# A change to a kernel

A Trainium2 kernel in raw Bass for eight cores. Each change is traced through the code before it is run; then its result is given, and at the end why.

## The inputs

From the reference program:

~~~python
D_MODEL = 1024
BATCH = 32
SEQ = 256
DEPTH = 2
DEC_BATCH = 8
DEC_SEQ = 4096
PAST_LEN = 256
GRID_W = 64
N_EVEN = (DEPTH + 1) // 2
N_ODD = DEPTH // 2
EPS = 1e-6
MLA_HEADS = 4
Q_LORA = 256
KV_LORA = 128
QK_NOPE = 128
QK_ROPE = 64
V_DIM = 128
MLA_WIDTH = MLA_HEADS * V_DIM
ROPE_THETA = 10000.0
Q_BLOCK = 128
POOL_WINDOWS = (2, 4, 8, 16)
POOL_GROUP = 128
POOL_WIDTH = len(POOL_WINDOWS) * POOL_GROUP
MIX_WIDTH_AB = MLA_WIDTH + POOL_WIDTH
SPLITS_AB = (Q_LORA, Q_LORA + KV_LORA, Q_LORA + KV_LORA + QK_ROPE,
             Q_LORA + KV_LORA + QK_ROPE + MLA_WIDTH,
             Q_LORA + KV_LORA + QK_ROPE + MLA_WIDTH + POOL_WIDTH)
IN_AB = Q_LORA + KV_LORA + QK_ROPE + MLA_WIDTH + 2 * POOL_WIDTH
CHUNK = 128
SGU_GROUPS = 4
C_WIDTH = D_MODEL
SGU_GROUP_DIM = C_WIDTH // SGU_GROUPS
IN_C = 3 * C_WIDTH
def setup_inputs(seed: int = 0) -> dict:
    key = jax.random.key(seed)
    ks = jax.random.split(key, 32)
    f32 = jnp.float32
    def nrm(k, shape, s=1.0):
        return jax.random.normal(k, shape, f32) * s
    def gain(k, shape):
        return 1.0 + 0.02 * jax.random.normal(k, shape, f32)
    D = D_MODEL
    return {
        "x_prompt": nrm(ks[0], (BATCH, SEQ, D)),
        "x_sample": nrm(ks[1], (DEC_BATCH, DEC_SEQ, D)),
        "cache_ckv": nrm(ks[2], (DEC_BATCH, N_EVEN, PAST_LEN, KV_LORA)),
        "cache_kpe": nrm(ks[3], (DEC_BATCH, N_EVEN, PAST_LEN, QK_ROPE)),
        "c": nrm(ks[4], (DEC_BATCH, D)),
        "c_ctx": nrm(ks[5], (D,)),
        "w_ada": nrm(ks[6], (DEPTH, D, 3 * D), 0.5 * D ** -0.5),
        "b_ada": nrm(ks[7], (DEPTH, 3 * D), 0.01),
        "norm_pre": gain(ks[8], (DEPTH, D)),
        "norm_post": gain(ks[9], (DEPTH, D)),
        "w_in_ap": nrm(ks[10], (N_EVEN, D, IN_AB), D ** -0.5),
        "q_norm": gain(ks[11], (N_EVEN, Q_LORA)),
        "w_uq": nrm(ks[12], (N_EVEN, Q_LORA, MLA_HEADS * (QK_NOPE + QK_ROPE)), Q_LORA ** -0.5),
        "kv_norm": gain(ks[13], (N_EVEN, KV_LORA)),
        "w_ukv": nrm(ks[14], (N_EVEN, KV_LORA, MLA_HEADS * (QK_NOPE + V_DIM)), KV_LORA ** -0.5),
        "w_pool": nrm(ks[15], (N_EVEN, len(POOL_WINDOWS), POOL_GROUP, POOL_GROUP), POOL_GROUP ** -0.5),
        "pool_scale": gain(ks[16], (N_EVEN, POOL_WIDTH)),
        "w_out_ap": nrm(ks[17], (N_EVEN, MIX_WIDTH_AB, D), MIX_WIDTH_AB ** -0.5),
        "w_in_c": nrm(ks[18], (N_ODD, D, IN_C), D ** -0.5),
        "sgu_ln_g": gain(ks[19], (N_ODD, C_WIDTH)),
        "sgu_ln_b": nrm(ks[20], (N_ODD, C_WIDTH), 0.01),
        "w_s": nrm(ks[21], (N_ODD, SGU_GROUPS, CHUNK, CHUNK), CHUNK ** -0.5),
        "b_s": gain(ks[22], (N_ODD, SGU_GROUPS, CHUNK)),
        "w_out_c": nrm(ks[23], (N_ODD, C_WIDTH, D), C_WIDTH ** -0.5),
    }
~~~

## The kernel

This version passes the check below. Parts that the changes do not touch are left out, as marked.

~~~python
import math
from contextlib import ExitStack
import numpy as np
import concourse.bass as bass
import concourse.mybir as mybir
from concourse.bass_utils import run_bass_kernel_spmd
F32 = mybir.dt.float32
BF16 = mybir.dt.bfloat16
AF = mybir.ActivationFunctionType
ALU = mybir.AluOpType
D = 1024
NCORES = 8
S_T = 4096
P_SEQ = 4
P_T = 256
PAST = 256
EPS = 1e-6
SM_SCALE = 192.0 ** -0.5
POOL_W = (2, 4, 8, 16)
QL0, KV0, KPE0, GA0, PI0, GB0 = 0, 256, 384, 448, 960, 1472
N_SB = S_T // 512
N_BLOCKS = N_SB + P_SEQ * P_T // 512
N_CACHED = (S_T + PAST) // 128
N_KEYS = N_CACHED + P_SEQ * P_T // 128
ARENA, ARENA_END = 16512, 229344
def block(b):
    sample = b < N_SB
    return dict(b=b, sample=sample, j=0 if sample else 1, key0=4 * b if sample else N_CACHED + 4 * (b - N_SB))
def make_plan():
# ... lines 30 to 33 left out
    def stage(k, adds=None, slot=False, **kw):
        if slot:
            sl = rot[0] % 4
            rot[0] += 1
            kw.update(sl=sl, sn=n["s%d" % sl])
            adds = dict(adds or {}, **{"s%d" % sl: 1})
        plan.append(dict(n, k=k, **kw))
        for name, by in (adds or {}).items():
            n[name] += by
        return plan[-1]
    def spots(k, last):
        return [(s["sl"], s["sn"] + 1) for s in plan if s["k"] == k][-last:]
    def norm1(b):
        stage("norm1", {"rs": 1, "sq": 4, "xn": 4}, **block(b))
    def trans1(b):
        for p in range(2):
            stage("trans1", {"t": 1}, slot=True, p=p, **block(b))
    def pooled(b, u_sl, sb_sl):
        for p in range(2):
            stage("pool", {"p": 1}, slot=True, p=p, u_sl=u_sl[2 * b:2 * b + 3], g_sl=sb_sl[2 * b:2 * b + 2], **block(b))
    stage("setup")
    rot[0] = 2
    stage("ada0", {"ada": 16}, slot=True)
    norm1(0)
    stage("ada0row", slot=True)
    stage("ada0fin", slot=True)
    trans1(0)
    u_sl, sb_sl = [], []
    for b in range(N_BLOCKS):
        B = block(b)
        stage("prefetch1", **B)
        t_sl = spots("trans1", 2)
        for p in range(2):
            stage("k", {"rs": 1, "sq": 4, "kd": 1}, slot=True, p=p, t_sl=t_sl, **B)
        if b == 0:
            stage("foldq", slot=True)
            for p in range(4):
                stage("foldu", slot=True, p=p)
        for p in range(2):
            stage("u", {"u": 1}, slot=True, p=p, fold_sl=spots("foldu", 4), **B)
        u_sl = spots("u", 2 * N_BLOCKS)
        if b + 1 < N_BLOCKS:
            norm1(b + 1)
        for p in range(2):
            stage("gate", {"g": 1}, slot=True, p=p, p_sl=(), **B)
        stage("qt", {"qt": 1}, slot=True, **B)
        if b == 0:
            stage("cache", slot=True)
# ... lines 82 to 97 left out
    def scores(f):
        if f < len(flat):
            i, u, jk = flat[f]
            sl = f % 2
            stage("s", {"s%d" % sl: 1}, i=i, jk=jk, sl=sl, sn=n["s%d" % sl], first=jk == 0 and u["hp"] == 0 and u["seq"] == 0,
                  **{k: u[k] for k in ("b", "sample", "hp", "seq", "key0")})
    def tail(f):
        for k, i, u, h, fin in later.pop(f, []):
            stage(k, {"m": 1}, i=i, h=h, **u)
            if fin:
                stage("store2", {"tail": 1}, **u)
                if u["b"] + 2 < N_BLOCKS:
                    stage("load2", **block(u["b"] + 2))
# ... lines 111 to 117 left out
        sl = f % 2
# ... lines 119 to 140 left out
    def out1(b, t):
        stage("a", {"rs": 1, "sq": 1, "a": 1}, slot=True, t=t, **block(b))
        return plan[-1]
    def out2(s):
        stage("a2", {"rs": 1, "sq": 1, "a2": 1}, psl=s["sl"], psn=s["sn"], prs=s["rs"], t=s["t"], **block(s["b"]))
        return plan[-1]
    def out3(s):
        stage("a3", {"a3": 1}, prs=s["rs"], t=s["t"], **block(s["b"]))
    def fin1(b, t):
        stage("d", {"rs": 1, "sq": 1, "d": 1}, slot=True, t=t, **block(b))
        return plan[-1]
    def fin2(s):
        stage("d2", {"d2": 1}, psl=s["sl"], psn=s["sn"], prs=s["rs"], t=s["t"], **block(s["b"]))
    def trans3(b):
        for p in range(2):
            stage("trans3", {"h": 1}, slot=True, p=p, **block(b))
    def vals(b, t):
        stage("v", {"rs": 1, "v": 1}, slot=True, t=t, t_sl=spots("trans3", 2), **block(b))
        return plan[-1]
    def vnorm(s):
        stage("vn", {"vn": 1}, prs=s["rs"], t=s["t"], pv=s["v"], **block(s["b"]))
    def ug(b, c):
        stage("ug", {"ug": 1}, slot=True, c=c, **block(b))
    def sv(b, c):
        stage("sv", {"sv": 1}, slot=True, c=c, **block(b))
# ... lines 166 to 231 left out
def build_program():
    nc = bass.Bass("TRN2", target_bir_lowering=False)
    def din(name, shape):
        return nc.dram_tensor(name, list(shape), F32, kind="ExternalInput").ap()
    def dout(name, shape):
        return nc.dram_tensor(name, list(shape), F32, kind="ExternalOutput").ap()
    xs = din("xs", [S_T, D])
    xp = din("xp", [P_SEQ * P_T, D])
    cckv = din("cckv", [PAST, 128])
    ckpe = din("ckpe", [PAST, 64])
    condT = din("condT", [128, 8, 2])
    w_ada0 = din("w_ada0", [D, 2 * D])
    w_ada1 = din("w_ada1", [32, 128, D])
    b_ada0 = din("b_ada0", [128, 2, 8])
    b_ada1 = din("b_ada1", [128, 4, 8])
    npre_c = din("npre_c", [128, 2, 8])
    npost_c = din("npost_c", [128, 2, 8])
    w_k = din("w_k", [D, 448])
    w_g = din("w_g", [D, D])
    w_piT = din("w_piT", [128, 4, D])
    w_pool = din("w_pool", [128, 4, 128])
    pscale = din("pscale", [1, 512])
    qnorm_c = din("qnorm_c", [128, 2])
    w_uqT = din("w_uqT", [128, 4, 256])
    w_ukT = din("w_ukT", [128, 4, 128])
    w_qpe = din("w_qpe", [128, 2, 4, 128])
    kvn = din("kvn", [1, 128])
# ... lines 259 to 261 left out
    ln_gc = din("ln_gc", [128, 8])
    ln_bc = din("ln_bc", [128, 8])
# ... lines 264 to 267 left out
    id2_d = din("id2", [128, 2])
# ... lines 269 to 275 left out
    q_d = nc.dram_tensor("q_d", [N_BLOCKS, 128, 6, 512], BF16, kind="Internal").ap()
    sa_d = nc.dram_tensor("sa_d", [N_BLOCKS, 128, 4, 512], F32, kind="Internal").ap()
    mix_d = nc.dram_tensor("mix_d", [N_BLOCKS, 128, 8, 512], BF16, kind="Internal").ap()
    gp_d = nc.dram_tensor("gp_d", [2, 2, D], F32, kind="Internal").ap()
    sc_d = nc.dram_tensor("sc_d", [2, D], F32, kind="Internal").ap()
    with ExitStack() as es:
        where = [ARENA]
        def at(name, shape, dt):
            size = int(np.prod(shape[1:])) * (4 if dt == F32 else 2)
            t = nc.alloc_sbuf_tensor_at("sb_" + name, list(shape), dt, offset=where[0])
            where[0] += -(-size // 32) * 32
            return t
# ... lines 288 to 290 left out
        kvn_bc = at("kvn_bc", [128, 128], F32)
        scT = at("scT", [128, 8, 2], F32)
        condc = at("condc", [128, 8, 2], F32)
        badac0 = at("badac0", [128, 2, 8], F32)
        badac1 = at("badac1", [128, 4, 8], F32)
        nprec = at("nprec", [128, 2, 8], F32)
        npostc = at("npostc", [128, 2, 8], F32)
        qnc = at("qnc", [128, 2], F32)
        lngc = at("lngc", [128, 8], F32)
        lnbc = at("lnbc", [128, 8], F32)
        mod0 = at("mod0", [128, 2, 8, 2], F32)
        mod1 = at("mod1", [128, 4, 8, 2], F32)
        Gc = [at("Gc%d" % l, [128, 8, 2], F32) for l in range(2)]
        Sc = [mod0[:, 0], mod1[:, 1]]
        gPc = at("gPc", [128, 2, 2, 8], F32)
        id2 = at("id2", [128, 2], F32)
        mhalf = at("mhalf", [128, 4], F32)
        ms = at("ms", [128, 8, 4], F32)
        epsd = at("epsd", [128, 8, 4], F32)
        rstd = at("rstd", [128, 8, 4], F32)
# ... lines 311 to 317 left out
        phase1 = where[0]
        x1 = at("x1", [128, 8, D], F32)
# ... lines 320 to 322 left out
        W_g = at("W_g", [128, 8, 1024], BF16)
        W_u = at("W_u", [128, 8, 512], BF16)
# ... lines 325 to 337 left out
        sa = at("sa", [128, 2, 4, 512], F32)
        sb = at("sb", [128, 4, 512], F32)
        where[0] = stage0
        ada_f = at("ada_f", [128, 8, D], F32)
        where[0] = stage0 + 36864
        temps = where[0]
        where[0] = phase1 + 40960
        ada_r = at("ada_r", [128, 2 * D], F32)
        where[0] = temps
        qb = at("qb", [128, 2, 6, 512], BF16)
        mixb = at("mixb", [128, 2, 4, 512], BF16)
# ... lines 349 to 351 left out
        end1 = where[0]
        where[0] = temps
        W_piT = at("W_piT", [128, 4, D], BF16)
        W_pool = at("W_pool", [128, 4, 128], BF16)
        W_uqT = at("W_uqT", [128, 4, 256], BF16)
        W_ukT = at("W_ukT", [128, 4, 128], BF16)
        psc_bc = at("psc_bc", [128, 512], F32)
        W_pef = at("W_pef", [128, 2, 4, 128], F32)
        where[0] = phase1
        q2 = at("q2", [128, 2, 6, 512], BF16)
        sa2 = at("sa2", [128, 2, 4, 512], F32)
        where[0] = phase1 + 32768
        PT = at("PT", [128, 2, D], BF16)
        where[0] = phase1 + 40960
# ... lines 366 to 377 left out
        where[0] = ARENA_END - 81920 - 4096
# ... lines 379 to 385 left out
        where[0] = early3
# ... lines 387 to 390 left out
        where[0] = base
# ... lines 392 to 409 left out
        SL = [es.enter_context(nc.psum_tensor("ps_%d" % i, [128, 1024], F32)) for i in range(4)]
# ... lines 411 to 414 left out
        def sem(name):
            return es.enter_context(nc.semaphore("s_" + name))
        full = [sem("full%d" % i) for i in range(4)]
        free = [sem("free%d" % i) for i in range(4)]
        full_o, free_o, full_m, free_m = sem("full_o"), sem("free_o"), sem("full_m"), sem("free_m")
        cond_in, small_in, pef_in, ident_in, foldq_in, foldu_in = sem("cond_in"), sem("small_in"), sem("pef_in"), sem("ident_in"), sem("foldq_in"), sem("foldu_in")
        wk_in, wga_in, wg_in, cache_in, wuv_in, ws_in = sem("wk_in"), sem("wga_in"), sem("wg_in"), sem("cache_in"), sem("wuv_in"), sem("ws_in")
        bands_in, w_out_in, w_inc_in, w_outc_in = sem("bands_in"), sem("w_out_in"), sem("w_inc_in"), sem("w_outc_in")
        ada_in = [sem("ada_in%d" % i) for i in range(8)]
        ada_done, sct_ok, mod0_ok = sem("ada_done"), sem("sct_ok"), sem("mod0_ok")
        x_in = [sem("x_in%d" % i) for i in range(2)]
        ropeT_in, ropeK_in = sem("ropeT_in"), sem("ropeK_in")
        sq_ok, rstd_ok, eps_ok, dve_step = sem("sq_ok"), sem("rstd_ok"), sem("eps_ok"), sem("dve_step")
# ... lines 428 to 433 left out
        scb_in, sc_out, adad_ok, gp_ok, gp_out = sem("scb_in"), sem("sc_out"), sem("adad_ok"), sem("gp_ok"), sem("gp_out")
# ... lines 435 to 442 left out
        w_g_v = w_g.rearrange("(k p) n -> p k n", p=128)
# ... lines 444 to 446 left out
        def rows(b, t0, nt, src, dst=False):
            r0 = b * 512 + t0 * 128 if b < N_SB else (b - N_SB) * 512 + t0 * 128
            ap = (xs if b < N_SB else xp) if src == "x" else (ys if b < N_SB else yp)
            return ap[r0:r0 + nt * 128, :].rearrange("(t p) c -> p t c", p=128)
        def key_tile(a, t):
            return (a["key0"] + t) * 128
        def O_acc(n_, width=129):
            return O_bank[n_ // 3][:, (n_ % 3) * 130:(n_ % 3) * 130 + width]
        def sync_program():
            e = nc.sync
            for a in plan:
                k = a["k"]
                if k == "setup":
                    e.dma_start(out=condc[:], in_=condT[:]).then_inc(cond_in, 16)
                elif k == "ada0":
                    for i in range(16):
                        if i == 8:
                            for dst, src in ((badac0, b_ada0), (badac1, b_ada1), (nprec, npre_c), (npostc, npost_c),
                                         (qnc, qnorm_c), (lngc, ln_gc), (lnbc, ln_bc), (id2, id2_d)):
                                e.dma_start(out=dst[:], in_=src[:]).then_inc(small_in, 16)
                            e.dma_start(out=kvn_bc[:], in_=kvn.partition_broadcast(128)).then_inc(small_in, 16)
                            for t in range(4):
                                e.dma_start(out=x1[:, t, :], in_=rows(0, t, 1, "x")[:, 0, :]).then_inc(x_in[0], 16)
                        if i >= 8:
                            e.wait_ge(ada_done, i - 7)
                        e.dma_start(out=ada_f[:, i % 8, :],
                                    in_=w_ada0[(i // 2) * 128:(i // 2 + 1) * 128, (i % 2) * D:(i % 2 + 1) * D]).then_inc(ada_in[i % 8], 16)
                    e.dma_start(out=W_pef[:], in_=w_qpe[:]).then_inc(pef_in, 16)
                    e.dma_start(out=psc_bc[:], in_=pscale.partition_broadcast(128)).then_inc(pef_in, 16)
                    e.dma_start(out=ropeK[:], in_=rope_k[0:512].rearrange("(t p) c -> p t c", p=128)).then_inc(ropeK_in, 16)
                    e.dma_start(out=ropeT[:], in_=rope_t[:, :, 0:512]).then_inc(ropeT_in, 16)
                    e.wait_ge(foldu_in, 32)
                    e.wait_ge(wga_in, 128)
                    for t in range(4):
                        e.dma_start(out=x1[:, 4 + t, :], in_=rows(1, t, 1, "x")[:, 0, :]).then_inc(x_in[1], 16)
                elif k == "prefetch1":
                    b = a["b"]
                    if b == 3:
                        for j in range(2):
                            e.dma_start(out=sc_d[j].rearrange("(c p) -> p c", p=128), in_=scT[:, :, j], allow_slow_non_contiguous=True).then_inc(sc_out, 16)
                    if b + 2 < N_BLOCKS:
                        e.wait_ge(xn_ok, 4 * (b + 1))
                        for t in range(4):
# ... lines 490 to 519 left out
                elif k == "end1":
                    for sl, v in a["p_sl"]:
                        e.wait_ge(free[sl], v)
                    b = N_BLOCKS - 1
                    e.dma_start(out=mix_d[b, :, 4:8, :], in_=mixb[:, b % 2]).then_inc(mixb_out[b % 2], 16)
                    e.wait_ge(sc_out, 32)
                    e.dma_start(out=bs_bc[:], in_=b_s.partition_broadcast(128)).then_inc(scb_in, 16)
                    for j in range(2):
                        e.dma_start(out=sc_bc[:, j, :], in_=sc_d[j:j + 1, :].partition_broadcast(128)).then_inc(scb_in, 16)
# ... lines 529 to 589 left out
        def tensor_program():
            e = nc.tensor
            def over_k(out, lhs, rhs, last):
                for kk in range(8):
                    ins = e.matmul(out, lhs(kk), rhs(kk), start=kk == 0, stop=kk == 7)
                if last is not None:
                    ins.then_inc(last)
            for a in plan:
                k = a["k"]
                if "sl" in a and k != "pv":
                    S, Sb, done = SL[a["sl"]], SLb[a["sl"]], full[a["sl"]]
                    if a["sn"]:
                        e.wait_ge(free[a["sl"]], a["sn"])
                if k == "ada0":
                    e.wait_ge(sct_ok, 1)
                    for i in range(16):
                        e.wait_ge(ada_in[i % 8], 16 * (i // 8 + 1))
                        for c in range(2):
                            ins = e.matmul(SL[2 + i % 2][0:2, c * 512:(c + 1) * 512], scT[:, i // 2, :],
                                           ada_f[:, i % 8, c * 512:(c + 1) * 512], start=i < 2, stop=i >= 14)
                        ins.then_inc(ada_done if i < 14 else full[2 + i % 2])
                elif k == "ada0fin":
                    for i in range(2):
                        e.wait_ge(free[2 + i], 1)
                    for i in range(16):
                        ins = e.matmul(S[:, 2 * i:2 * i + 2], ada_r[0:2, i * 128:(i + 1) * 128], id2[0:2, :], start=True, stop=True)
                    ins.then_inc(done)
                elif k == "foldq":
# ... lines 618 to 740 left out
                elif k == "pv":
# ... lines 742 to 744 left out
                    P_ = PT[:, a["sl"]]
# ... lines 746 to 826 left out
        def scalar_program():
            e = nc.scalar
            def square(out, src, scale, sq, col):
                if sq >= 2:
                    e.wait_ge(sq_ok, sq - 1)
                e.activation(out=out, in_=src, func=AF.Square, scale=scale, accum_out=col).then_inc(sq_ok)
            for a in plan:
                k = a["k"]
                r = a["rs"] % 8
                if k == "setup":
                    e.wait_ge(cond_in, 16)
                    e.activation(out=scT[:], in_=condc[:], func=AF.Silu).then_inc(sct_ok)
                elif k == "norm1":
                    p = a["b"] % 2
                    e.wait_ge(x_in[p], 64 * (a["b"] // 2 + 1))
                    for t in range(4):
                        square(junk1[:, (a["sq"] + t) % 2], x1[:, 4 * p + t, :], 1.0 / 32.0, a["sq"] + t, ms[:, r, t:t + 1])
                elif k == "ada0row":
                    e.wait_ge(full[2], 1)
                    e.activation(out=ada_r[0:2, 0:D], in_=SL[2][0:2, :], func=AF.Identity).then_inc(free[2])
                elif k == "trans1" and a["p"] == 0:
                    if a["b"] == 0:
                        e.wait_ge(mod0_ok, 1)
                    e.wait_ge(full[a["sl"]], a["sn"] + 1)
# ... lines 851 to 858 left out
                            s_ = a["sq"] + 2 * i + n_
                            square(junk1[:, s_ % 2, 0:w], SL[a["sl"]][:, i * 512 + c0:i * 512 + c0 + w], w ** -0.5, s_,
                                   ms[:, r, 2 * i + n_:2 * i + n_ + 1])
                elif k == "u":
                    e.wait_ge(full[a["sl"]], a["sn"] + 1)
                    u0 = (4 * a["b"] + 2 * a["p"]) % 12
                    e.activation(out=u_ring[:, u0:u0 + 2, :].rearrange("p t c -> p (t c)"), in_=SL[a["sl"]][:], func=AF.Identity).then_inc(free[a["sl"]])
# ... lines 866 to 914 left out
        def vector_program():
            e = nc.vector
            steps = [0]
            def step(ins):
                ins.then_inc(dve_step)
                steps[0] += 1
            def after_step():
                e.wait_ge(dve_step, steps[0])
            for a in plan:
                k = a["k"]
                if "sl" in a:
                    S, Sb, sl, sn = SL[a["sl"]], SLb[a["sl"]], a["sl"], a["sn"]
                if k == "setup":
                    e.memset(ckv_aug[:, :, 128:130], 1.0)
                    e.memset(ones[:], 1.0)
                elif k == "ada0row":
                    e.wait_ge(full[3], 1)
                    e.tensor_copy(out=ada_r[0:2, D:2 * D], in_=SL[3][0:2, :]).then_inc(free[3])
                elif k == "ada0fin":
                    e.wait_ge(small_in, 144)
                    e.wait_ge(full[sl], sn + 1)
                    src = S[:, 0:32].rearrange("p (a c j) -> p a c j", a=2, c=8)
                    for j in range(2):
                        ins = e.tensor_tensor(out=mod0[:, :, :, j], in0=src[:, :, :, j], in1=badac0[:], op=ALU.add)
                    ins.then_inc(free[sl])
                    e.wait_ge(free[sl], sn + 1)
                    for j in range(2):
                        ins = e.scalar_tensor_tensor(out=Gc[0][:, :, j], in0=mod0[:, 1, :, j], scalar=1.0, in1=nprec[:, 0, :],
                                                     op0=ALU.add, op1=ALU.mult)
                    ins.then_inc(mod0_ok)
                    e.wait_ge(mod0_ok, 1)
                elif k == "foldq":
                    e.wait_ge(pef_in, 32)
                    e.wait_ge(full[sl], sn + 1)
                    for m in range(2):
                        ins = e.tensor_scalar(out=W_q[:, m, 0:4, :].rearrange("p h c -> p (h c)"), in0=S[:, m * 512:(m + 1) * 512],
# ... lines 951 to 954 left out
                                              scalar1=qnc[:, m:m + 1], scalar2=None, op0=ALU.mult)
                        ins.then_inc(w_ok)
                    e.wait_ge(free[sl], sn + 1)
                elif k == "foldu":
                    e.wait_ge(pef_in, 32)
                    e.wait_ge(full[sl], sn + 1)
                    for i in range(2):
                        ins = e.tensor_tensor(out=W_u[:, 2 * a["p"] + i, :], in0=S[:, i * 512:(i + 1) * 512], in1=psc_bc[:], op=ALU.mult)
                    ins.then_inc(free[sl])
                elif k == "norm1":
                    p, r = a["b"] % 2, a["rs"]
                    e.wait_ge(rstd_ok, r + 1)
                    for t in range(4):
                        e.tensor_scalar(out=xn[:, t, :], in0=x1[:, 4 * p + t, :], scalar1=rstd[:, r % 8, t:t + 1], scalar2=None,
                                        op0=ALU.mult).then_inc(xn_ok)
                elif k == "trans1" and a["p"] == 1:
                    e.wait_ge(full[sl], sn + 1)
                    for c in range(4):
                        ins = e.tensor_scalar(out=hT[:, 4 + c, :], in0=Sb[:, c * 512:(c + 1) * 512], scalar1=Gc[0][:, 4 + c, a["j"]:a["j"] + 1],
                                              scalar2=Sc[0][:, 4 + c, a["j"]:a["j"] + 1], op0=ALU.mult, op1=ALU.add)
                    ins.then_inc(free[sl])
                elif k == "k":
# ... lines 977 to 990 left out
                    if sample:
                        if p == 0:
                            e.wait_ge(ropeK_in, 16 * (a["b"] + 1))
                        C, R = ropeK[:, 2 * p:2 * p + 2, 0:64], ropeK[:, 2 * p:2 * p + 2, 64:128]
# ... lines 995 to 1021 left out
                elif k == "pool":
# ... lines 1023 to 1025 left out
                        e.wait_ge(mixb_out[b % 2], 16 * (b // 2))
                    for sl2, v in a["g_sl"]:
                        e.wait_ge(free[sl2], v)
                    e.tensor_tensor(out=mixb[:, b % 2, 2 * p:2 * p + 2].rearrange("p t c -> p (t c)"), in0=S[:],
                                    in1=sb[:, 2 * p:2 * p + 2].rearrange("p t c -> p (t c)"), op=ALU.mult).then_inc(free[sl])
                elif k == "q" and a["p"] >= 2:
                    b, hp = a["b"], a["p"] - 2
                    dst = qb[:, b % 2, 4 + hp, :]
# ... lines 1034 to 1190 left out
        def gpsimd_program():
            e = nc.gpsimd
            def root(src, r, w):
                e.tensor_scalar(out=epsd[:, r % 8, 0:w], in0=src, scalar1=EPS, scalar2=None, op0=ALU.add).then_inc(eps_ok)
                e.wait_ge(eps_ok, r + 2)
                e.tensor_tensor(out=rstd[:, r % 8, 0:w], in0=epsd[:, r % 8, 0:w], in1=mhalf[:, 0:w], op=ALU.pow).then_inc(rstd_ok)
            for a in plan:
# ... lines 1198 to 1203 left out
                    for kk in range(8):
                        e.dma_start(out=W_k[:, kk, :], in_=w_k_v[:, kk, :]).then_inc(wk_in, 16)
                elif k == "ada0":
                    e.wait_ge(ada_done, 12)
                    e.dma_start(out=W_pool[:], in_=w_pool[:]).then_inc(foldu_in, 16)
                    e.dma_start(out=W_piT[:], in_=w_piT[:]).then_inc(foldu_in, 16)
                elif k == "norm1":
                    e.wait_ge(sq_ok, a["sq"] + 4)
                    root(ms[:, a["rs"] % 8, 0:4], a["rs"], 4)
                    if a["b"] == 0:
                        for kk in range(8):
                            e.dma_start(out=W_g[:, kk, 0:512], in_=w_g_v[:, kk, 0:512]).then_inc(wga_in, 16)
                        for kk in range(8):
                            e.dma_start(out=W_g[:, kk, 512:1024], in_=w_g_v[:, kk, 512:1024]).then_inc(wg_in, 16)
                        e.dma_start(out=ckv_aug[:, N_CACHED - 2:N_CACHED, 0:128], in_=cckv.rearrange("(t p) c -> p t c", p=128)).then_inc(cache_in, 16)
# ... lines 1219 to 1249 left out
def _host_constants():
    ident = np.eye(128, dtype=np.float32)
    T = 512
    bands = np.zeros((128, 4, 416), np.float32)
    t = np.arange(T)
    for g, w in enumerate(POOL_W):
        lo = np.clip(t - w // 2, 0, T)
        hi = np.clip(t + w - w // 2, 0, T)
        A = np.zeros((T, T), np.float64)
# ... lines 1259 to 1271 left out
    C = np.concatenate([np.cos(ar), np.cos(ar), np.cos(ac), np.cos(ac)], axis=1)
    S = np.concatenate([-np.sin(ar), np.sin(ar), -np.sin(ac), np.sin(ac)], axis=1)
# ... lines 1274 to 1276 left out
_NC_CACHE = {}
def make_in_maps(x_prompt, x_sample, cache_ckv, cache_kpe, c, c_ctx, w_ada, b_ada, norm_pre, norm_post,
# ... lines 1279 to 1289 left out
    wa = f(w_ada)
    ba = f(b_ada).reshape(2, 3, 8, 128)
    rest = ((0, 2), (1, 0), (1, 1), (1, 2))
    shared = dict(
        w_ada0=f(wa[0][:, 0:2 * D]),
        w_ada1=f(np.concatenate([wa[l][:, p * D:(p + 1) * D].T.reshape(8, 128, D) for l, p in rest])),
        b_ada0=f(ba[0, 0:2].transpose(2, 0, 1)),
        b_ada1=f(np.stack([ba[l, p] for l, p in rest]).transpose(2, 0, 1)),
        npre_c=f(f(norm_pre).reshape(2, 8, 128).transpose(2, 0, 1)),
        npost_c=f(f(norm_post).reshape(2, 8, 128).transpose(2, 0, 1)),
        w_k=f(w_in[:, QL0:GA0]),
        w_g=f(np.concatenate([w_in[:, GA0:PI0], w_in[:, GB0:GB0 + 512]], axis=1)),
        w_piT=f(w_in[:, PI0:GB0].reshape(D, 4, 128).transpose(2, 1, 0)),
        w_pool=f(f(w_pool)[0].transpose(1, 0, 2)),
        pscale=f(pool_scale)[0].reshape(1, 512),
        qnorm_c=f(f(q_norm)[0].reshape(2, 128).T),
        w_uqT=f(w_uq4[:, :, 0:128].transpose(2, 1, 0)),
        w_ukT=f(w_ukv4[:, :, 0:128].transpose(2, 1, 0)),
        w_qpe=f(w_qpe.reshape(2, 128, 4, 128).transpose(1, 0, 2, 3)),
        kvn=f(kv_norm)[0].reshape(1, 128),
# ... lines 1310 to 1312 left out
        ln_gc=f(f(sgu_ln_g)[0].reshape(8, 128).T),
        ln_bc=f(f(sgu_ln_b)[0].reshape(8, 128).T),
# ... lines 1315 to 1320 left out
    for core in range(ncores):
        cond = np.stack([c[core], c_ctx], axis=0)
        m = dict(shared)
        m["xs"] = x_sample[core]
        m["xp"] = f(x_prompt[core * p_seq:(core + 1) * p_seq].reshape(p_seq * P_T, D))
        m["cckv"] = cache_ckv[core, 0]
        m["ckpe"] = cache_kpe[core, 0]
        m["condT"] = f(cond.reshape(2, 8, 128).transpose(2, 1, 0))
        in_maps.append(m)
    return in_maps
def assemble(outs, ncores=NCORES, p_seq=P_SEQ):
    y_sample = np.stack([outs[i]["ys"] for i in range(ncores)], axis=0).astype(np.float32)
    y_prompt = np.concatenate([outs[i]["yp"].reshape(p_seq, P_T, D) for i in range(ncores)], axis=0).astype(np.float32)
    new_ckv = np.concatenate([outs[i]["nckv"].reshape(p_seq, 1, P_T, 128) for i in range(ncores)], axis=0).astype(np.float32)
    new_kpe = np.concatenate([outs[i]["nkpe"].reshape(p_seq, 1, P_T, 64) for i in range(ncores)], axis=0).astype(np.float32)
    return (y_prompt, y_sample, new_ckv, new_kpe)
def kernel(**inputs):
    in_maps = make_in_maps(**inputs)
    if "nc" not in _NC_CACHE:
        _NC_CACHE["nc"] = build_program()
    res = run_bass_kernel_spmd(_NC_CACHE["nc"], in_maps, core_ids=list(range(NCORES)))
    return assemble(res.results)
~~~

## The check

Each version is built for the chip and then run in the instruction-level simulator with its race detector on. The run must end, and the outputs must be finite and agree with the reference within bounds. A version can fail by a data race, a semaphore race, a deadlock, NaN or inf, wrong values, a read of memory that it has not written, or a refusal by the build. The simulator fills memory that was never written with NaN and refuses most reads of bytes that still belong to an earlier tile.

## Change 1, to the kernel above

~~~diff
--- before.py
+++ after.py
@@ -23,6 +23,7 @@
 N_CACHED = (S_T + PAST) // 128
 N_KEYS = N_CACHED + P_SEQ * P_T // 128
 ARENA, ARENA_END = 16512, 229344
+S_SLOTS = (1, 2)
 def block(b):
     sample = b < N_SB
     return dict(b=b, sample=sample, j=0 if sample else 1, key0=4 * b if sample else N_CACHED + 4 * (b - N_SB))
@@ -48,16 +49,20 @@
     def trans1(b):
         for p in range(2):
             stage("trans1", {"t": 1}, slot=True, p=p, **block(b))
+    def gates1(B):
+        for p in range(2):
+            stage("gate", {"g": 1}, slot=True, p=p, p_sl=(), **B)
     def pooled(b, u_sl, sb_sl):
         for p in range(2):
             stage("pool", {"p": 1}, slot=True, p=p, u_sl=u_sl[2 * b:2 * b + 3], g_sl=sb_sl[2 * b:2 * b + 2], **block(b))
     stage("setup")
     rot[0] = 2
-    stage("ada0", {"ada": 16}, slot=True)
+    stage("ada0", slot=True)
     norm1(0)
-    stage("ada0row", slot=True)
+    trans1(0)
     stage("ada0fin", slot=True)
-    trans1(0)
+    for sl, v in spots("trans1", 2):
+        stage("evac1", sl=sl, sn=v - 1, p=int((sl, v) == spots("trans1", 1)[0]), **block(0))
     u_sl, sb_sl = [], []
     for b in range(N_BLOCKS):
         B = block(b)
@@ -66,6 +71,7 @@
         for p in range(2):
             stage("k", {"rs": 1, "sq": 4, "kd": 1}, slot=True, p=p, t_sl=t_sl, **B)
         if b == 0:
+            gates1(B)
             stage("foldq", slot=True)
             for p in range(4):
                 stage("foldu", slot=True, p=p)
@@ -74,8 +80,8 @@
         u_sl = spots("u", 2 * N_BLOCKS)
         if b + 1 < N_BLOCKS:
             norm1(b + 1)
-        for p in range(2):
-            stage("gate", {"g": 1}, slot=True, p=p, p_sl=(), **B)
+        if b:
+            gates1(B)
         stage("qt", {"qt": 1}, slot=True, **B)
         if b == 0:
             stage("cache", slot=True)
@@ -240,7 +246,9 @@
     cckv = din("cckv", [PAST, 128])
     ckpe = din("ckpe", [PAST, 64])
     condT = din("condT", [128, 8, 2])
-    w_ada0 = din("w_ada0", [D, 2 * D])
+    w_ada0s = din("w_ada0s", [D, D])
+    w_ada0b = din("w_ada0b", [8, 128, D])
+    cond = din("cond", [2, D])
     w_ada1 = din("w_ada1", [32, 128, D])
     b_ada0 = din("b_ada0", [128, 2, 8])
     b_ada1 = din("b_ada1", [128, 4, 8])
@@ -250,7 +258,7 @@
     w_g = din("w_g", [D, D])
     w_piT = din("w_piT", [128, 4, D])
     w_pool = din("w_pool", [128, 4, 128])
-    pscale = din("pscale", [1, 512])
+    pscale_c = din("pscale_c", [128, 4])
     qnorm_c = din("qnorm_c", [128, 2])
     w_uqT = din("w_uqT", [128, 4, 256])
     w_ukT = din("w_ukT", [128, 4, 128])
@@ -304,6 +312,7 @@
         Sc = [mod0[:, 0], mod1[:, 1]]
         gPc = at("gPc", [128, 2, 2, 8], F32)
         id2 = at("id2", [128, 2], F32)
+        psc = at("psc", [128, 4], F32)
         mhalf = at("mhalf", [128, 4], F32)
         ms = at("ms", [128, 8, 4], F32)
         epsd = at("epsd", [128, 8, 4], F32)
@@ -338,11 +347,11 @@
         sa = at("sa", [128, 2, 4, 512], F32)
         sb = at("sb", [128, 4, 512], F32)
         where[0] = stage0
-        ada_f = at("ada_f", [128, 8, D], F32)
+        ada_f0 = at("ada_f0", [128, 8, D], F32)
         where[0] = stage0 + 36864
         temps = where[0]
         where[0] = phase1 + 40960
-        ada_r = at("ada_r", [128, 2 * D], F32)
+        ada_r = at("ada_r", [128, D], F32)
         where[0] = temps
         qb = at("qb", [128, 2, 6, 512], BF16)
         mixb = at("mixb", [128, 2, 4, 512], BF16)
@@ -355,8 +364,16 @@
         W_pool = at("W_pool", [128, 4, 128], BF16)
         W_uqT = at("W_uqT", [128, 4, 256], BF16)
         W_ukT = at("W_ukT", [128, 4, 128], BF16)
-        psc_bc = at("psc_bc", [128, 512], F32)
         W_pef = at("W_pef", [128, 2, 4, 128], F32)
+        where[0] = end1 - 8192
+        sc0 = at("sc0", [128, 2, D], F32)
+        where[0] = phase1 + 16384
+        ada_f1 = at("ada_f1", [128, 4, D], F32)
+        where[0] = phase1 + 32768 + 8192 + 8192 + 7168
+        ada_f2 = at("ada_f2", [128, 4, D], F32)
+        ada_j0 = at("ada_j0", [128, 2, D], BF16)
+        ada_p = [ada_f2[:, 0], ada_f2[:, 1], ada_f1[:, 0], ada_f1[:, 1]] + [ada_f0[:, 2 * i] for i in range(4)]
+        ada_d = [ada_f2[:, 2], ada_f2[:, 3], ada_f1[:, 2], ada_f1[:, 3]] + [ada_f0[:, 2 * i + 1] for i in range(4)]
         where[0] = phase1
         q2 = at("q2", [128, 2, 6, 512], BF16)
         sa2 = at("sa2", [128, 2, 4, 512], F32)
@@ -420,8 +437,9 @@
         cond_in, small_in, pef_in, ident_in, foldq_in, foldu_in = sem("cond_in"), sem("small_in"), sem("pef_in"), sem("ident_in"), sem("foldq_in"), sem("foldu_in")
         wk_in, wga_in, wg_in, cache_in, wuv_in, ws_in = sem("wk_in"), sem("wga_in"), sem("wg_in"), sem("cache_in"), sem("wuv_in"), sem("ws_in")
         bands_in, w_out_in, w_inc_in, w_outc_in = sem("bands_in"), sem("w_out_in"), sem("w_inc_in"), sem("w_outc_in")
-        ada_in = [sem("ada_in%d" % i) for i in range(8)]
-        ada_done, sct_ok, mod0_ok = sem("ada_done"), sem("sct_ok"), sem("mod0_ok")
+        adap_in, adad_in = [sem("adap_in%d" % i) for i in range(8)], [sem("adad_in%d" % i) for i in range(8)]
+        adap_done, mods_ok, ident2_in = sem("adap_done"), sem("mods_ok"), sem("ident2_in")
+        sct_ok, mod0_ok = sem("sct_ok"), sem("mod0_ok")
         x_in = [sem("x_in%d" % i) for i in range(2)]
         ropeT_in, ropeK_in = sem("ropeT_in"), sem("ropeK_in")
         sq_ok, rstd_ok, eps_ok, dve_step = sem("sq_ok"), sem("rstd_ok"), sem("eps_ok"), sem("dve_step")
@@ -458,32 +476,21 @@
                 k = a["k"]
                 if k == "setup":
                     e.dma_start(out=condc[:], in_=condT[:]).then_inc(cond_in, 16)
+                    e.dma_start(out=sc0[:].rearrange("p j c -> p (j c)"), in_=cond.rearrange("j c -> (j c)").unsqueeze(0).partition_broadcast(128)).then_inc(cond_in, 16)
                 elif k == "ada0":
-                    for i in range(16):
-                        if i == 8:
-                            for dst, src in ((badac0, b_ada0), (badac1, b_ada1), (nprec, npre_c), (npostc, npost_c),
-                                         (qnc, qnorm_c), (lngc, ln_gc), (lnbc, ln_bc), (id2, id2_d)):
-                                e.dma_start(out=dst[:], in_=src[:]).then_inc(small_in, 16)
-                            e.dma_start(out=kvn_bc[:], in_=kvn.partition_broadcast(128)).then_inc(small_in, 16)
-                            for t in range(4):
-                                e.dma_start(out=x1[:, t, :], in_=rows(0, t, 1, "x")[:, 0, :]).then_inc(x_in[0], 16)
-                        if i >= 8:
-                            e.wait_ge(ada_done, i - 7)
-                        e.dma_start(out=ada_f[:, i % 8, :],
-                                    in_=w_ada0[(i // 2) * 128:(i // 2 + 1) * 128, (i % 2) * D:(i % 2 + 1) * D]).then_inc(ada_in[i % 8], 16)
+                    for i in range(8):
+                        e.dma_start(out=ada_p[i], in_=w_ada0s[i * 128:(i + 1) * 128, :]).then_inc(adap_in[i], 16)
+                        e.dma_start(out=ada_d[i], in_=w_ada0b[i]).then_inc(adad_in[i], 16)
+                    e.wait_ge(sct_ok, 3)
+                    e.dma_start(out=sc_d.rearrange("j c -> (j c)").unsqueeze(0), in_=sc0[0:1].rearrange("p j c -> p (j c)")).then_inc(sc_out, 16)
                     e.dma_start(out=W_pef[:], in_=w_qpe[:]).then_inc(pef_in, 16)
-                    e.dma_start(out=psc_bc[:], in_=pscale.partition_broadcast(128)).then_inc(pef_in, 16)
                     e.dma_start(out=ropeK[:], in_=rope_k[0:512].rearrange("(t p) c -> p t c", p=128)).then_inc(ropeK_in, 16)
                     e.dma_start(out=ropeT[:], in_=rope_t[:, :, 0:512]).then_inc(ropeT_in, 16)
                     e.wait_ge(foldu_in, 32)
-                    e.wait_ge(wga_in, 128)
                     for t in range(4):
                         e.dma_start(out=x1[:, 4 + t, :], in_=rows(1, t, 1, "x")[:, 0, :]).then_inc(x_in[1], 16)
                 elif k == "prefetch1":
                     b = a["b"]
-                    if b == 3:
-                        for j in range(2):
-                            e.dma_start(out=sc_d[j].rearrange("(c p) -> p c", p=128), in_=scT[:, :, j], allow_slow_non_contiguous=True).then_inc(sc_out, 16)
                     if b + 2 < N_BLOCKS:
                         e.wait_ge(xn_ok, 4 * (b + 1))
                         for t in range(4):
@@ -522,7 +529,7 @@
                         e.wait_ge(free[sl], v)
                     b = N_BLOCKS - 1
                     e.dma_start(out=mix_d[b, :, 4:8, :], in_=mixb[:, b % 2]).then_inc(mixb_out[b % 2], 16)
-                    e.wait_ge(sc_out, 32)
+                    e.wait_ge(sc_out, 16)
                     e.dma_start(out=bs_bc[:], in_=b_s.partition_broadcast(128)).then_inc(scb_in, 16)
                     for j in range(2):
                         e.dma_start(out=sc_bc[:, j, :], in_=sc_d[j:j + 1, :].partition_broadcast(128)).then_inc(scb_in, 16)
@@ -596,22 +603,21 @@
                     ins.then_inc(last)
             for a in plan:
                 k = a["k"]
-                if "sl" in a and k != "pv":
+                if "sl" in a and k not in ("pv", "evac1"):
                     S, Sb, done = SL[a["sl"]], SLb[a["sl"]], full[a["sl"]]
                     if a["sn"]:
                         e.wait_ge(free[a["sl"]], a["sn"])
                 if k == "ada0":
                     e.wait_ge(sct_ok, 1)
-                    for i in range(16):
-                        e.wait_ge(ada_in[i % 8], 16 * (i // 8 + 1))
+                    for i in range(8):
+                        e.wait_ge(adap_in[i], 16)
                         for c in range(2):
-                            ins = e.matmul(SL[2 + i % 2][0:2, c * 512:(c + 1) * 512], scT[:, i // 2, :],
-                                           ada_f[:, i % 8, c * 512:(c + 1) * 512], start=i < 2, stop=i >= 14)
-                        ins.then_inc(ada_done if i < 14 else full[2 + i % 2])
+                            ins = e.matmul(S[0:2, c * 512:(c + 1) * 512], scT[:, i, :], ada_p[i][:, c * 512:(c + 1) * 512], start=i == 0, stop=i == 7)
+                        ins.then_inc(adap_done if i < 7 else done)
                 elif k == "ada0fin":
-                    for i in range(2):
-                        e.wait_ge(free[2 + i], 1)
-                    for i in range(16):
+                    e.wait_ge(ident2_in, 16)
+                    e.wait_ge(free[2], 1)
+                    for i in range(8):
                         ins = e.matmul(S[:, 2 * i:2 * i + 2], ada_r[0:2, i * 128:(i + 1) * 128], id2[0:2, :], start=True, stop=True)
                     ins.then_inc(done)
                 elif k == "foldq":
@@ -834,17 +840,26 @@
                 k = a["k"]
                 r = a["rs"] % 8
                 if k == "setup":
-                    e.wait_ge(cond_in, 16)
+                    for dst, src in ((badac0, b_ada0), (badac1, b_ada1), (nprec, npre_c), (npostc, npost_c), (qnc, qnorm_c), (lngc, ln_gc),
+                                     (lnbc, ln_bc), (psc, pscale_c)):
+                        e.dma_start(out=dst[:], in_=src[:]).then_inc(small_in, 16)
+                    e.dma_start(out=kvn_bc[:], in_=kvn.partition_broadcast(128)).then_inc(small_in, 16)
+                    e.dma_start(out=id2[:], in_=id2_d[:]).then_inc(ident2_in, 16)
+                    for t in range(4):
+                        e.dma_start(out=x1[:, t, :], in_=rows(0, t, 1, "x")[:, 0, :]).then_inc(x_in[0], 16)
+                    e.wait_ge(cond_in, 32)
                     e.activation(out=scT[:], in_=condc[:], func=AF.Silu).then_inc(sct_ok)
+                    for j in range(2):
+                        e.activation(out=sc0[:, j], in_=sc0[:, j], func=AF.Silu).then_inc(sct_ok)
                 elif k == "norm1":
                     p = a["b"] % 2
                     e.wait_ge(x_in[p], 64 * (a["b"] // 2 + 1))
                     for t in range(4):
                         square(junk1[:, (a["sq"] + t) % 2], x1[:, 4 * p + t, :], 1.0 / 32.0, a["sq"] + t, ms[:, r, t:t + 1])
-                elif k == "ada0row":
+                elif k == "ada0fin":
                     e.wait_ge(full[2], 1)
-                    e.activation(out=ada_r[0:2, 0:D], in_=SL[2][0:2, :], func=AF.Identity).then_inc(free[2])
-                elif k == "trans1" and a["p"] == 0:
+                    e.activation(out=ada_r[0:2, :], in_=SL[2][0:2, :], func=AF.Identity).then_inc(free[2])
+                elif k == ("trans1" if a.get("b") else "evac1") and a["p"] == 0:
                     if a["b"] == 0:
                         e.wait_ge(mod0_ok, 1)
                     e.wait_ge(full[a["sl"]], a["sn"] + 1)
@@ -859,6 +874,10 @@
                             s_ = a["sq"] + 2 * i + n_
                             square(junk1[:, s_ % 2, 0:w], SL[a["sl"]][:, i * 512 + c0:i * 512 + c0 + w], w ** -0.5, s_,
                                    ms[:, r, 2 * i + n_:2 * i + n_ + 1])
+                elif k == "foldu":
+                    e.wait_ge(full[a["sl"]], a["sn"] + 1)
+                    e.activation(out=W_u[:, 2 * a["p"]:2 * a["p"] + 2, :].rearrange("p k c -> p (k c)"), in_=SL[a["sl"]][:],
+                                 func=AF.Identity).then_inc(free[a["sl"]])
                 elif k == "u":
                     e.wait_ge(full[a["sl"]], a["sn"] + 1)
                     u0 = (4 * a["b"] + 2 * a["p"]) % 12
@@ -920,6 +939,14 @@
                 steps[0] += 1
             def after_step():
                 e.wait_ge(dve_step, steps[0])
+            def modulation(i):
+                e.wait_ge(sct_ok, 3)
+                e.wait_ge(adad_in[i], 16)
+                for j in range(2):
+                    if i:
+                        e.wait_ge(mods_ok, 2 * i - 1 + j)
+                    e.scalar_tensor_tensor(out=ada_j0[:, j], in0=ada_d[i], scalar=1.0, in1=sc0[:, j], op0=ALU.mult, op1=ALU.mult,
+                                           accum_out=mod0[:, 0, i, j:j + 1]).then_inc(mods_ok)
             for a in plan:
                 k = a["k"]
                 if "sl" in a:
@@ -927,15 +954,18 @@
                 if k == "setup":
                     e.memset(ckv_aug[:, :, 128:130], 1.0)
                     e.memset(ones[:], 1.0)
-                elif k == "ada0row":
-                    e.wait_ge(full[3], 1)
-                    e.tensor_copy(out=ada_r[0:2, D:2 * D], in_=SL[3][0:2, :]).then_inc(free[3])
+                elif k == "ada0":
+                    for i in range(6):
+                        modulation(i)
                 elif k == "ada0fin":
+                    for i in range(6, 8):
+                        modulation(i)
                     e.wait_ge(small_in, 144)
+                    e.wait_ge(mods_ok, 16)
                     e.wait_ge(full[sl], sn + 1)
-                    src = S[:, 0:32].rearrange("p (a c j) -> p a c j", a=2, c=8)
                     for j in range(2):
-                        ins = e.tensor_tensor(out=mod0[:, :, :, j], in0=src[:, :, :, j], in1=badac0[:], op=ALU.add)
+                        e.tensor_tensor(out=mod0[:, 1, :, j], in0=S[:, 0:16].rearrange("p (c j) -> p c j", j=2)[:, :, j], in1=badac0[:, 1], op=ALU.add)
+                        ins = e.tensor_tensor(out=mod0[:, 0, :, j], in0=mod0[:, 0, :, j], in1=badac0[:, 0], op=ALU.add)
                     ins.then_inc(free[sl])
                     e.wait_ge(free[sl], sn + 1)
                     for j in range(2):
@@ -944,7 +974,7 @@
                     ins.then_inc(mod0_ok)
                     e.wait_ge(mod0_ok, 1)
                 elif k == "foldq":
-                    e.wait_ge(pef_in, 32)
+                    e.wait_ge(pef_in, 16)
                     e.wait_ge(full[sl], sn + 1)
                     for m in range(2):
                         ins = e.tensor_scalar(out=W_q[:, m, 0:4, :].rearrange("p h c -> p (h c)"), in0=S[:, m * 512:(m + 1) * 512],
@@ -955,19 +985,13 @@
                                               scalar1=qnc[:, m:m + 1], scalar2=None, op0=ALU.mult)
                         ins.then_inc(w_ok)
                     e.wait_ge(free[sl], sn + 1)
-                elif k == "foldu":
-                    e.wait_ge(pef_in, 32)
-                    e.wait_ge(full[sl], sn + 1)
-                    for i in range(2):
-                        ins = e.tensor_tensor(out=W_u[:, 2 * a["p"] + i, :], in0=S[:, i * 512:(i + 1) * 512], in1=psc_bc[:], op=ALU.mult)
-                    ins.then_inc(free[sl])
                 elif k == "norm1":
                     p, r = a["b"] % 2, a["rs"]
                     e.wait_ge(rstd_ok, r + 1)
                     for t in range(4):
                         e.tensor_scalar(out=xn[:, t, :], in0=x1[:, 4 * p + t, :], scalar1=rstd[:, r % 8, t:t + 1], scalar2=None,
                                         op0=ALU.mult).then_inc(xn_ok)
-                elif k == "trans1" and a["p"] == 1:
+                elif k == ("trans1" if a.get("b") else "evac1") and a["p"] == 1:
                     e.wait_ge(full[sl], sn + 1)
                     for c in range(4):
                         ins = e.tensor_scalar(out=hT[:, 4 + c, :], in0=Sb[:, c * 512:(c + 1) * 512], scalar1=Gc[0][:, 4 + c, a["j"]:a["j"] + 1],
@@ -1026,8 +1050,11 @@
                         e.wait_ge(mixb_out[b % 2], 16 * (b // 2))
                     for sl2, v in a["g_sl"]:
                         e.wait_ge(free[sl2], v)
-                    e.tensor_tensor(out=mixb[:, b % 2, 2 * p:2 * p + 2].rearrange("p t c -> p (t c)"), in0=S[:],
-                                    in1=sb[:, 2 * p:2 * p + 2].rearrange("p t c -> p (t c)"), op=ALU.mult).then_inc(free[sl])
+                    for i in range(2):
+                        g = 2 * p + i
+                        ins = e.scalar_tensor_tensor(out=mixb[:, b % 2, g], in0=S[:, i * 512:(i + 1) * 512], scalar=psc[:, g:g + 1], in1=sb[:, g],
+                                                     op0=ALU.mult, op1=ALU.mult)
+                    ins.then_inc(free[sl])
                 elif k == "q" and a["p"] >= 2:
                     b, hp = a["b"], a["p"] - 2
                     dst = qb[:, b % 2, 4 + hp, :]
@@ -1204,15 +1231,16 @@
                     for kk in range(8):
                         e.dma_start(out=W_k[:, kk, :], in_=w_k_v[:, kk, :]).then_inc(wk_in, 16)
                 elif k == "ada0":
-                    e.wait_ge(ada_done, 12)
+                    e.wait_ge(adap_done, 6)
+                    e.wait_ge(mods_ok, 8)
+                    for kk in range(8):
+                        e.dma_start(out=W_g[:, kk, 0:512], in_=w_g_v[:, kk, 0:512]).then_inc(wga_in, 16)
                     e.dma_start(out=W_pool[:], in_=w_pool[:]).then_inc(foldu_in, 16)
                     e.dma_start(out=W_piT[:], in_=w_piT[:]).then_inc(foldu_in, 16)
                 elif k == "norm1":
                     e.wait_ge(sq_ok, a["sq"] + 4)
                     root(ms[:, a["rs"] % 8, 0:4], a["rs"], 4)
                     if a["b"] == 0:
-                        for kk in range(8):
-                            e.dma_start(out=W_g[:, kk, 0:512], in_=w_g_v[:, kk, 0:512]).then_inc(wga_in, 16)
                         for kk in range(8):
                             e.dma_start(out=W_g[:, kk, 512:1024], in_=w_g_v[:, kk, 512:1024]).then_inc(wg_in, 16)
                         e.dma_start(out=ckv_aug[:, N_CACHED - 2:N_CACHED, 0:128], in_=cckv.rearrange("(t p) c -> p t c", p=128)).then_inc(cache_in, 16)
@@ -1291,7 +1319,8 @@
     ba = f(b_ada).reshape(2, 3, 8, 128)
     rest = ((0, 2), (1, 0), (1, 1), (1, 2))
     shared = dict(
-        w_ada0=f(wa[0][:, 0:2 * D]),
+        w_ada0s=f(wa[0][:, D:2 * D]),
+        w_ada0b=f(wa[0][:, 0:D].T.reshape(8, 128, D)),
         w_ada1=f(np.concatenate([wa[l][:, p * D:(p + 1) * D].T.reshape(8, 128, D) for l, p in rest])),
         b_ada0=f(ba[0, 0:2].transpose(2, 0, 1)),
         b_ada1=f(np.stack([ba[l, p] for l, p in rest]).transpose(2, 0, 1)),
@@ -1301,7 +1330,7 @@
         w_g=f(np.concatenate([w_in[:, GA0:PI0], w_in[:, GB0:GB0 + 512]], axis=1)),
         w_piT=f(w_in[:, PI0:GB0].reshape(D, 4, 128).transpose(2, 1, 0)),
         w_pool=f(f(w_pool)[0].transpose(1, 0, 2)),
-        pscale=f(pool_scale)[0].reshape(1, 512),
+        pscale_c=f(f(pool_scale)[0].reshape(4, 128).T),
         qnorm_c=f(f(q_norm)[0].reshape(2, 128).T),
         w_uqT=f(w_uq4[:, :, 0:128].transpose(2, 1, 0)),
         w_ukT=f(w_ukv4[:, :, 0:128].transpose(2, 1, 0)),
@@ -1325,6 +1354,7 @@
         m["xp"] = f(x_prompt[core * p_seq:(core + 1) * p_seq].reshape(p_seq * P_T, D))
         m["cckv"] = cache_ckv[core, 0]
         m["ckpe"] = cache_kpe[core, 0]
+        m["cond"] = f(cond)
         m["condT"] = f(cond.reshape(2, 8, 128).transpose(2, 1, 0))
         in_maps.append(m)
     return in_maps
~~~

### Trace

1. The hunks, in order:
   - `S_SLOTS` is a new constant with no printed use.
   - Plan: `ada0row` is removed, `trans1(0)` moves ahead of `ada0fin`, `evac1` stages appear, and block 0's gates move before `foldq`.
   - Inputs: `w_ada0` splits into `w_ada0s` and `w_ada0b`; `cond` is added; `pscale` becomes `pscale_c`.
   - SBUF: `psc`, `ada_f0/1/2`, `sc0` and `ada_j0` appear; `ada_r` halves; `psc_bc` goes.
   - Semaphores: `adap_in`, `adad_in`, `adap_done`, `mods_ok` and `ident2_in` replace `ada_in` and `ada_done`.
   - Sync: the new loads; `sc_d` is stored from `sc0` in `ada0`; the `b == 3` store goes; `end1` waits `sc_out` 16.
   - Tensor: 16 row matmuls (two for each of 8 pieces), then 8 transposing matmuls.
   - Scalar: small loads, Silu on `sc0`, `ada_r`, `evac1`, `foldu`.
   - Vector: `modulation`, the new `ada0fin`, `pool` scaling.
   - GpSimd: the first half of `W_g` moves to `ada0`. Host: matching arrays.

2. Slots. From `rot[0] = 2`: `ada0` takes 2 (sn 0), `trans1` 3 and 0, `ada0fin` 1. `spots` gives (3,1) and (0,1), so `evac1` carries (3, sn 0, p 0) and (0, sn 0, p 1). Block 0 then runs k on 2 and 3, gates 0 and 1, `foldq` 2, `foldu` 3, 0, 1, 2, and `u` 3, 0. k on slot 2 waits `free[2]` ≥ 1, given by `.then_inc(free[2])` in scalar `ada0fin`. k on slot 3 waits `free[3]` ≥ 1, given by the first `evac1`. Tensor skips `evac1`, so it adds no wait there. The counts agree.

3. Could the first stages deadlock? GpSimd waits `adap_done` 6; tensor gives 7 (`i < 7`). It waits `mods_ok` 8; vector gives 12 in stage `ada0`, before its `rstd_ok` wait in `norm1`. Tensor's `trans1(0)` needs `xn`, which follows GpSimd's root. Scalar does the squares first and then waits `full[2]`, set by the last row matmul, at i = 7. Vector's `ada0fin` gives increments 13 to 16, meeting `mods_ok` 16. `sct_ok` reaches 3 from scT and two Silus after `cond_in` 32, from two DMAs. No cycle in the printed lines.

4. Small counts. `small_in`: eight loads plus `kvn_bc` is nine, 144. `id2` has `ident2_in`. `pef_in` has one load, and the waits became 16. `wga_in` still totals 128; its removed sync wait leaves `foldu_in` 32. `sc_out` totals 16 and `end1` waits 16.

5. Is `modulation` safe on one engine? For i = 0 there is no wait; i = 1, j = 0 waits 1 and j = 1 waits 2; i = 7 waits 14 and 15. Each wait covers the previous writer of the same `ada_j0[:, j]`. The accumulators are read after `mods_ok` 16, which is the wait the Trainium skill (VectorE page) asks for on a same-engine read after write. The add of `badac0` ends in `free[sl]`, waited before `Gc`.

6. Weight buffers. `x1` takes 32768 bytes. `ada_f2` starts at phase1+56320, consistent with `W_g` at 56320..72704 if the three unprinted allocations are 8192, 8192 and 7168 bytes; then `ada_j0` falls on the start of `W_u`. `ada_f2` holds pieces 0 and 1 and `ada_f1` pieces 2 and 3. Both are consumed once `adap_done` ≥ 6 and `mods_ok` ≥ 8, which GpSimd waits before loading `W_g`. The x1[:, 4:8] loads wait `foldu_in` 32, whose DMAs are issued behind those same waits. `W_u` is written by scalar `foldu`, after its `mod0_ok` wait, hence after every `ada_j0` write. `ada_r` at phase1+40960 is read by tensor before `mod0_ok`, and `evac1` writes hT after it. These close.

7. Values. `w_ada0b[i]` puts output column i·128+p on partition p, multiplied by `sc0[:, j]` along D: the shift in `mod0[:, 0]`. The scale comes from `w_ada0s`, so `Sc` and `Gc` keep their meaning. `psc[p, g]` holds pool_scale[128g+p], and `pool` applies it per group: the pool matmul is linear, so moving the factor out of `W_u` is valid. `scalar_tensor_tensor` has one PSUM tensor input, as the PSUM page requires. `sc_d` keeps natural order.

8. Who owns the bytes of `sc0`? It is placed by `where[0] = end1 - 8192`, so it covers the last 8192 bytes of the phase-1 buffers: the unprinted allocations of lines 349 to 351, or `mixb` if those are small. Before block 0 its writers are the sync DMA and two Silus, ordered by `cond_in` and `sct_ok`. Vector's reads finish before `mod0_ok`. Whether a square's `junk1` lies there is not printed and is not assumed.

9. `sc0` has another reader: `e.dma_start(out=sc_d..., in_=sc0[0:1]...).then_inc(sc_out, 16)`. Before the change, `sc_d` was read from `scT`, which lies in the resident area ahead of `phase1`, so waiting only at `end1` was harmless. Now the source is scratch that block 0 onward reuses. The only printed wait on `sc_out` is still in `end1`, after the last block.

10. Does another edge prove that the read is complete? Sync issues `W_pef` behind it, and vector waits `pef_in` 16. The Trainium skill's DMA page says completion is not FIFO per issuing engine, so `pef_in` is not taken here as proof of the `sc_d` store's read. `foldu_in` belongs to other DMAs. `mods_ok` and `mod0_ok` cover only vector's reads. An unseen early wait on `sc_out` is unlikely: its first increment used to come at block 3.

11. Does a phase-1 writer reach partition 0 of those bytes? Everything below `end1` after `temps` is a phase-1 work buffer. With nothing behind `mixb`, it is `mixb` itself, written by `pool`; otherwise it includes the unprinted buffers. This trace has not established an order of that write against the DMA's read. Unprinted here is which instruction writes first, not the absence of a `sc_out` wait.

12. Weighing: slots, counts, modulation order and values close. The one open access is the `sc_d` store reading reusable `sc0` while its completion is awaited only at `end1`. The read would normally finish early, so values would survive, but the detector should report an unordered DMA read and overwrite. The forecast is a data race, with doubt because the overwriting line is not printed.

Verdict before the run: it fails with a data race (chance of passing: 39 in 100).

### Result

The version passed the check. It also gave the right result on a Trainium2 chip.

## Why change 1 passed

A near version deadlocked:

~~~text
DeadlockException: Deadlock detected!
simulate(): machine quiescent with 5 timeline(s) still parked — deadlock:
  Core 0: ACT waits for PE, PE waits for ACT.
  Core 0: ACT is stuck at I-16437 (EventSemaphore, just before kernel.py:838): s_full2 (Sem102) is 1 and must be >= 2. PE I-1566 (Matmult, kernel.py:601) would add 1, but comes 19 instructions after I-1547, where PE is stuck; 108 more instructions would add to it.
  Core 0: PE is stuck at I-1547 (EventSemaphore, just after kernel.py:621): s_free2 (Sem106) is 0 and must be >= 1. ACT I-16466 (Activation, kernel.py:879) would add 1, but comes 29 instructions after I-16437, where ACT is stuck; 108 more instructions would add to it.
[cut]
~~~

From that version to this one:

~~~diff
--- before.py
+++ after.py
@@ -439,5 +439,5 @@
         bands_in, w_out_in, w_inc_in, w_outc_in = sem("bands_in"), sem("w_out_in"), sem("w_inc_in"), sem("w_outc_in")
         adap_in, adad_in = [sem("adap_in%d" % i) for i in range(8)], [sem("adad_in%d" % i) for i in range(8)]
-        adap_done, mods_ok, row_ok, ident2_in = sem("adap_done"), sem("mods_ok"), sem("row_ok"), sem("ident2_in")
+        adap_done, mods_ok, ident2_in = sem("adap_done"), sem("mods_ok"), sem("ident2_in")
         sct_ok, mod0_ok = sem("sct_ok"), sem("mod0_ok")
         x_in = [sem("x_in%d" % i) for i in range(2)]
@@ -617,5 +617,5 @@
                 elif k == "ada0fin":
                     e.wait_ge(ident2_in, 16)
-                    e.wait_ge(row_ok, 1)
+                    e.wait_ge(free[2], 1)
                     for i in range(8):
                         ins = e.matmul(S[:, 2 * i:2 * i + 2], ada_r[0:2, i * 128:(i + 1) * 128], id2[0:2, :], start=True, stop=True)
@@ -859,5 +859,5 @@
                 elif k == "ada0fin":
                     e.wait_ge(full[2], 1)
-                    e.activation(out=ada_r[0:2, :], in_=SL[2][0:2, :], func=AF.Identity).then_inc(row_ok)
+                    e.activation(out=ada_r[0:2, :], in_=SL[2][0:2, :], func=AF.Identity).then_inc(free[2])
                 elif k == ("trans1" if a.get("b") else "evac1") and a["p"] == 0:
                     if a["b"] == 0:
~~~

The riskiest place is slot 2, whose PSUM holds the `ada0` row sums. Tensor fills it with `S[0:2, ...]` and signals `full[2]`. Scalar then copies it out with `e.activation(out=ada_r[0:2, :], in_=SL[2][0:2, :], func=AF.Identity).then_inc(free[2])`. That one increment does two jobs. It tells tensor that `ada_r` is ready (`e.wait_ge(free[2], 1)` in `ada0fin`), and it pays the count that the next user of slot 2, the first `k` stage with sn 1, needs from `e.wait_ge(free[a["sl"]], a["sn"])`.

The plan raises a slot's count once for every stage taken with `slot=True`, so each such stage owes exactly one increment of `free`. This rule comes from the code.

The near version sent the copy's increment to `row_ok`. `ada_r` was still ordered, but `free[2]` stayed at 0. The message shows this: PE is stuck with `s_free2` 0, needing 1, and ACT is stuck with `s_full2` 1, needing 2, which a PE instruction behind that wait would supply. By the line numbers of the second diff, line 621 is the `ada0fin` matmul, so PE's wait is that of the next stage to take slot 2, the first `k` stage. With `free[2]` restored the counts agree and the cycle is gone.

The trace in hindsight. Steps 11 and 12 went wrong. Step 9's "The only printed wait on `sc_out` is still in `end1`" is true of the printed lines, but step 11 took it for the absence of any such wait and turned an unprinted overwriting write into a forecast of a race. It assumed an unordered writer of `sc0`'s bytes without naming that instruction or its waits. The printed text shows `sc0` over the tail of the phase-1 area, but neither its first later writer nor that writer's waits. It supports an open question only. The pass says only that the detector reported nothing there. Step 10's "unlikely" was likewise a guess.

Step 2 had the decisive fact: `k` on slot 2 waits for `free[2]` ≥ 1, which scalar's `ada0fin` gives. It closed correctly, but step 12 then ranked the unproved `sc0` suspicion above it. Step 3's "No cycle" held.

Step 5 miscounted one pair: `2 * i - 1 + j` gives 13 and 14 for i = 7, not 14 and 15, and its conclusion that each wait covers the previous writer holds with those values. Step 4's "the waits became 16" fits only the `pef_in` wait in `foldq`, since the one in `foldu` was removed.

Step 6 inferred three unprinted sizes from the offset; that is consistent, not proved.

To carry over. When a change moves the copy that empties a rotating PSUM slot, check that it still increments that slot's `free` semaphore once, since a private semaphore orders the copied data but leaves the slot's next user waiting.
